# A change to a kernel

A Trainium2 kernel in raw Bass. Each change is traced through the code before it is run; then its result is given, and at the end why.

## The inputs

From the reference program:

~~~python
D_MODEL = 2048
BATCH = 1
SEQ = 512
DEPTH = 1
CHUNK = 64
D_MIX = D_MODEL
ATTN_WIDTH = D_MIX // 2
SSD_WIDTH = D_MIX - ATTN_WIDTH
ATTN_HEAD_DIM = 128
ATTN_Q_HEADS = ATTN_WIDTH // ATTN_HEAD_DIM
ATTN_KV_HEADS = 2
ROPE_THETA = 500000.0
ROPE_PARTIAL_DIV = 4
IDX_HEADS = 16
IDX_HEAD_DIM = 64
IDX_TOPK_MAX = 256
Q_BLOCK = 128
SSD_HEAD_DIM = 64
SSD_HEADS = SSD_WIDTH // SSD_HEAD_DIM
SSD_GROUPS = 4
SSD_HEADS_PER_GROUP = SSD_HEADS // SSD_GROUPS
SSD_STATE = 128
SSD_CONV = 4
SSD_CHUNK = CHUNK
SSD_XBC_WIDTH = SSD_WIDTH + 2 * SSD_GROUPS * SSD_STATE
DEEPNORM_ALPHA = (2.0 * DEPTH) ** 0.25
DEEPNORM_BETA = (8.0 * DEPTH) ** -0.25
LN_EPS = 1e-5
RMS_EPS = 1e-5
IN_WIDTHS = (
    ATTN_Q_HEADS * ATTN_HEAD_DIM,
    ATTN_KV_HEADS * ATTN_HEAD_DIM,
    ATTN_KV_HEADS * ATTN_HEAD_DIM,
    ATTN_WIDTH,
    IDX_HEADS * IDX_HEAD_DIM,
    IDX_HEAD_DIM,
    IDX_HEADS,
    SSD_WIDTH,
    SSD_XBC_WIDTH,
    SSD_HEADS,
)
IN_TOTAL = sum(IN_WIDTHS)
VALUE_COL = 2
def setup_inputs(seed=0):
    out = dict(first_inputs(seed))
    for name, value in second_inputs(seed + 1).items():
        if name != "x":
            out[name + "_2"] = value
    return out
def setup_inputs(seed=0):
    import zlib
    import numpy as np
    out = dict(_drawn_inputs(seed))
    spreads = {}
    factors = {'conv_b': 7.585,
     'ln_b': 3.834,
     'norm1_g_2': 5.291,
     'gm_norm_g_2': 8.0,
     'gm_bs_2': 4.269,
     'q_norm_g_2': 8.0,
     'k_norm_g_2': 8.0,
     'out_norm_g_2': 6.091,
     'norm2_g_2': 4.954,
     'b_group_2': 8.0,
     'b_route_2': 8.0}
    for name, (base, spread) in spreads.items():
        noise = np.random.default_rng([zlib.crc32(name.encode()), seed]).standard_normal(out[name].shape)
        drawn = base * np.exp(spread * noise) if base else spread * noise
        out[name] = __import__('jax').numpy.asarray(drawn.astype(out[name].dtype))
    for name, factor in factors.items():
        out[name] = (out[name] * factor).astype(out[name].dtype)
    return out
~~~

## The kernel

This version passes the check below. Parts that the changes do not touch are left out, as marked.

~~~python
import concourse.bass as bass
from concourse import mybir
from contextlib import ExitStack
import numpy as np
F32 = mybir.dt.float32
I32 = mybir.dt.int32
ALU = mybir.AluOpType
ACT = mybir.ActivationFunctionType
AX = mybir.AxisListType
P = 128
S = 512
D = 2048
TT = S // P
KD = D // P
BLK = 64
NE, NG, EPG, DE = 32, 4, 8, 256
NOVER = 16
NCOL = NE + NOVER + 2
# ... lines 19 to 28 left out
def host_constants():
# ... lines 30 to 40 left out
    parts = {
# ... lines 42 to 46 left out
        "neg_ones": -np.ones((P, P)),
        "ones": np.ones((P, P)),
        "late_chunk": ((p < 64) & (f >= 64)),
        "cos_a": cos_a, "sin_a": sin_a, "cos_i": cos_i, "sin_i": sin_i,
        "thresholds": np.broadcast_to((np.arange(8) * BLK).astype(np.float32)[None, :], (P, 8)),
        "block_no": np.broadcast_to(np.arange(BLK, dtype=np.float32)[None, :], (P, BLK)),
        "pick_no": (tok[:, None, :] + np.array([1.0, 1.0 + S])[None, :, None]).reshape(P, 2 * TT),
        "half_off": p // BLK - 2.0,
        "nowhere": 4.0 * S * 8 + 2.0 * p,
        "rank4": np.broadcast_to((4.0 - np.arange(4))[None, :], (P, 4)),
        "rank8": np.broadcast_to((8.0 - np.arange(8))[None, :], (P, 8)),
        "own32": (np.arange(32)[None, :] == p % 32),
    }
    at, cols, out = 0, {}, []
    for name, a in parts.items():
# ... lines 62 to 66 left out
CONST, COLS = host_constants()
# ... lines 68 to 70 left out
    def do(self, ins, sem=None, value=None):
# ... lines 72 to 80 left out
    def settle(self):
        self.eng.wait_ge(*self.last)
def program(nc, a, out):
    ctx = ExitStack()
    with ctx:
# ... lines 86 to 88 left out
        def sem(name):
            if name not in sems:
                sems[name] = ctx.enter_context(nc.semaphore(name))
            return sems[name]
# ... lines 93 to 96 left out
        RA = sb("RA", [P, 10240])
        RG = sb("RG", [P, 6144])
        cst = sb("cst", [P, CONST.shape[1]])
        C = {k: cst[:, i:j] for k, (i, j) in COLS.items()}
        ident = C["ident"]
# ... lines 102 to 122 left out
        after = RA[:, 9216:9344]
# ... lines 124 to 128 left out
        kiT = sb("kiT", [P, S])[:, :]
        V = RA[:, 1536:2560].rearrange("p (t e) -> p t e", t=TT)
        BIAS = [RA[:, 3072:3200], RA[:, 3200:3456], RA[:, 9216:9600], RA[:, 2560:3072]]
        R = [RA[:, b:b + 512] for b in (3584, 4096, 7680, 8192)]
# ... lines 133 to 145 left out
        T2 = RA[:, 4096:6144].rearrange("p (t e) -> p t e", t=TT)
        V2 = RA[:, 6144:8192].rearrange("p (t e) -> p t e", t=TT)
        SQ = RA[:, 8192:10240].rearrange("p (t e) -> p t e", t=TT)
# ... lines 149 to 155 left out
        def tri(part, j):
            return part[:, off[j]:off[j] + S - P * j]
# ... lines 158 to 166 left out
        xg = [RA[:, 2048 + 1024 * u:3072 + 1024 * u] for u in range(2)]
        xgx = [x.rearrange("p (q j) -> p j q", j=8) for x in xg]
        xgT = [RG[:, 4096 + 1024 * u:4096 + 1024 * (u + 1)].rearrange("p (j h s) -> p j h s", j=8, h=2) for u in range(2)]
        yb = [RA[:, 1024 * u:1024 * u + 1024] for u in range(2)]
# ... lines 171 to 181 left out
        BV = RA[:, 9728:9728 + 8 * NCOL].rearrange("p (m b) -> p m b", m=8)
# ... lines 183 to 206 left out
        nm = sb("nm", [P, 2, 4])
# ... lines 208 to 247 left out
        passed = RA[:, 6144:6200].rearrange("p (m n) -> p m n", n=7)
        over_of = RA[0:1, 8704:8704 + NOVER * NE].rearrange("p (b e) -> p b e", e=NE)
        spent = [x[:, :, :].rearrange("p t h -> p (t h)") for x in (dt_, dtA, nacum, tot)]
        nbk, bend = spent[2][:, 0:NE], spent[2][:, NE:2 * NE]
        own_e, rank_, full64, shift, slot, blk = (spent[3][:, 8 * n:8 * n + 8] for n in range(6))
        fsc = RA[:, 6200:6200 + NCOL]
        fgo = RA[:, 6250:6250 + NCOL]
        gi = spent[0][:, 0:NCOL].bitcast(I32)
        si = spent[1][:, 0:NCOL].bitcast(I32)
        blke = RA[0:1, 9216:9216 + NOVER]
        blki = sb("blki", [1, NOVER], I32)
        nbi = sb("nbi", [1, 1], I32)
        IDX = [sb(f"IDX{u}", [P, 1], I32) for u in range(2)]
        ODX = [sb(f"ODX{u}", [P, 1], I32) for u in range(2)]
        gates_d = nc.dram_tensor("gates_d", (2, D), F32, kind="Internal").ap()
        xn2_d = nc.dram_tensor("xn2_d", (S, D), F32, kind="Internal").ap()
        go_d = nc.dram_tensor("go_d", (P, NOVER + 2), I32, kind="Internal").ap()
        back_d = nc.dram_tensor("back_d", (P, NOVER + 2), I32, kind="Internal").ap()
        ys_d = nc.dram_tensor("ys_d", (2 * S, D), F32, kind="Internal").ap()
        w_in, w_out, w_in2, w_out2 = a["w_in"][0], a["w_out"][0], a["w_in_2"][0], a["w_out_2"][0]
        chunks = [("xbc", w_in, C_XBC + 512 * i, 512, 16, False) for i in range(4)]
        chunks += [("small", w_in, None, 96, 16, True)]
        chunks += [("z", w_in, C_Z + 512 * i, 512, 16, True) for i in range(2)]
        chunks += [("qi", w_in, C_QI + 512 * i, 512, 16, True) for i in range(2)]
        chunks += [("q", w_in, C_Q + 512 * i, 512, 16, True) for i in range(2)]
        chunks += [("kv", w_in, C_K, 512, 16, True)]
        chunks += [("za", w_in, C_ZA + 512 * i, 512, 16, False) for i in range(2)]
        chunks += [("out", w_out, 512 * i, 512, 16, True) for i in range(4)]
        chunks += [(k, w_in2, c, 512, 16, True) for k, c in (("q2", 1024), ("k2", 1536), ("v2", 2048), ("va", 512), ("ua", 0))]
        chunks += [("out2", w_out2, 512 * i, 512, 8, True) for i in range(4)]
        first = {}
        for n, ch in enumerate(chunks):
            first.setdefault(ch[0], n)
# ... lines 281 to 293 left out
        def plan_aux(key):
            plan(key, 4 + aux[0] % 4)
            aux[0] += 1
        def posts(c):
            kind = chunks[c][0]
            i = c - first[kind]
            if kind == "xbc":
                return [("T", c, j) for j in range(4)] if i < 3 else []
            if kind in ("q", "qi", "q2", "k2"):
                return [("T", c, j) for j in range(4)]
            return []
        MODSUM_AT = {(2, 10): 0, (5, 2): 1, (9, 4): 2, (13, 4): 3, (15, 4): 4}
        MODSUM = {18: 5}
        MODSTEPS = {0: 8, 1: 8, 2: 8, 3: 8, 8: 8, 11: 8, 14: 10, 15: 8, 16: 8}
        SSD_MODSTEPS = 8
        Z_AT = first["z"]
        SSD_FIRST = 7
        def at_step(t):
            return Z_AT + t // KD, t % KD
        KI_AT, CUM_AT = at_step(4), at_step(5)
        FRONT_AT = {at_step(SSD_FIRST + 2 * i): i for i in range(16)}
        BACK_AT = {at_step(SSD_FIRST + 2 + 2 * i): i for i in range(16)}
        GATED_AT = (first["qi"] + 1, 1)
        STAGES = [list(range(0, 18)), list(range(18, 27))]
        IX_AT = first["q"]
        IX = [(hd + u, i) for hd in range(0, IH, 2) for i in range(1, TT) for u in range(2)]
        TURN_QI_AT = (IX_AT, 4)
        INDEX_AT = {(IX_AT + (6 + n) // KD, (6 + n) % KD): range(4 * n, 4 * n + 4) for n in range(len(IX) // 4)}
        ZA_AT = first["za"]
        def att_step(t):
            return ZA_AT + t // KD, t % KD
        HALVES = [(g, i, hh) for g in range(KVH) for i in range(TT) for hh in range(2)]
        LOGITS_AT, TURN_AT, PV_AT = {}, {}, {}
        t = 4
        for u, (g, i, hh) in enumerate(HALVES):
            LOGITS_AT[t] = u
            for f in range(i // 2 + 1):
                TURN_AT[t + 2 + f] = (u, f)
            PV_AT[t + 3 + i // 2] = u
            t += 1 + i // 2
        KV_AT = att_step(3)
        SB_AT = first["va"]
        SCORES_AT, LOGA_AT, SUMS_AT, HEAD_AT, SPATIAL_AT = {1: 0, 7: 1, 13: 2, 19: 3}, {5: 0, 11: 1, 17: 2, 24: 3}, {7: 0, 13: 1, 19: 2, 26: 3}, {11: 0, 17: 1, 23: 2, 30: 3}, 31
        GATED2_AT = (first["out2"], 3)
        FOLD_AT = (first["out2"] + 1, 6)
        TURN_ROWS_AT = {(first["out2"] + 2, 2 + n): (2 * n, 2 * n + 1) for n in range(4)}
        LAST2 = first["out2"] + 3
        ATT_MODSTEPS = [1, 3, 5, 7, 9, 11, 13, 15, 21, 23, 25, 27, 29, 31]
        for kt in range(KD):
            plan_aux(("xT", kt))
        plan_aux("pack")
        def plan_inside(c):
            for kt in range(KD):
                if (c, kt) in MODSUM_AT:
                    plan_aux(("mod", MODSUM_AT[c, kt]))
                if (c, kt) == TURN_QI_AT:
                    for k in posts(IX_AT - 1):
                        plan_aux(k)
                for m in INDEX_AT.get((c, kt), ()):
                    hd, i = IX[m]
                    plan_aux(("IX", i, hd))
                if (c, kt) == KI_AT:
                    plan_aux(("T", first["small"], 0))
                if (c, kt) == CUM_AT:
                    plan_aux("cum")
# ... lines 359 to 367 left out
                if (c, kt) == GATED_AT:
                    for ct in range(8):
                        plan_aux(("ZT", ct))
                if (c, kt) == KV_AT:
                    for j in range(KVH):
                        plan_aux(("T", first["kv"], j))
                t = KD * (c - SB_AT) + kt
                if t in SUMS_AT:
                    plan(("O", SUMS_AT[t]), 7)
                if t in SCORES_AT:
                    for j in range(3):
                        plan(("Z", SCORES_AT[t], j), 4 + j)
                if t in HEAD_AT:
                    plan(("yT", HEAD_AT[t]), 7)
                if t == SPATIAL_AT:
# ... lines 383 to 396 left out
                if t in LOGITS_AT:
                    for r in range(2):
                        plan(("S", LOGITS_AT[t], r), 4 + r)
        for n, stage in enumerate(STAGES):
            for c in stage:
                for j in range(4):
                    plan(("P", c, j), j)
                plan_inside(c)
                if c in MODSUM:
                    plan_aux(("mod", MODSUM[c]))
                if c > stage[0] and c != IX_AT:
                    for k in posts(c - 1):
                        plan_aux(k)
            for k in posts(stage[-1]):
                plan_aux(k)
            if n == 0:
                for tt in range(TT):
                    for q in range(4):
                        plan_aux(("hT", tt, q))
                plan_aux("wsT")
            if n == 1:
# ... lines 418 to 424 left out
                plan("slots", 4)
        bank_full = [sem(f"bank_full{i}") for i in range(8)]
        bank_free = [sem(f"bank_free{i}") for i in range(8)]
        def filled(eng, key):
            b, n = use[key]
            eng.wait_ge(bank_full[b], n + 1)
            return ps[b]
        def freed(key):
            b, n = use[key]
            return bank_free[b], n + 1
# ... lines 435 to 444 left out
        LAST_OUT, FIRST_IN = first["out"] + 3, first["q2"]
# ... lines 446 to 451 left out
        def _(sp):
# ... lines 453 to 465 left out
            by_k = lambda x, v: x[v * D:(v + 3) * D].rearrange("(v p k) -> p v k", v=3, k=KD)
            by_half = lambda x, v: x[v * D:(v + 1) * D].rearrange("(h q j) -> q h j", h=2, j=8)
# ... lines 468 to 471 left out
            SMALL.append((bmod[:, 5, :], a["b_mod_2"][5 * D:6 * D].rearrange("(p k) -> p k", k=KD)))
            SMALL.append((lmod[:, 5, :], a["mod_layer_2"][0, 5 * D:6 * D].rearrange("(p k) -> p k", k=KD)))
# ... lines 474 to 487 left out
            for c, q in loads:
# ... lines 489 to 502 left out
                if (c, q) == (first["out2"] + 1, 1):
                    filled(sp, ("P", first["ua"], 3))
                    expert_piece(0)
                    expert_piece(1)
                if (c, q) == (first["out2"] + 2, 1):
# ... lines 508 to 534 left out
            with sp.Fori(0, NOVER // 2) as i:
                with sp.If(i * 2 < over):
                    for u in range(2):
                        e = sp.value_load(blki[0:1, bass.ds(i * 2 + u, 1)], min_val=0, max_val=NE - 1)
# ... lines 539 to 545 left out
            for tt in range(TT):
                for k in range(2):
                    sp.dma_start(picked[tt][k], ys_d[k * S + tt * P:k * S + (tt + 1) * P, :]).then_inc(sem(f"picked_landed{tt}"), 16)
        @block.gpsimd
        def _(pool):
# ... lines 551 to 557 left out
            for s in range(6 * KD):
# ... lines 559 to 577 left out
                pool.dma_start(mring[:, s % 2, :], wm[:, kt, v * D:(v + 1) * D]).then_inc(mod_landed[s % 2], 16)
# ... lines 579 to 583 left out
                part = slice(1024 * h, 1024 * h + 1024)
                pool.dma_start(WR[:, 8 * h:8 * h + 8, 0:4], a["w_group_2"][0, part].rearrange("(q j) n -> q j n", j=8)).then_inc(sem("router_landed"), 16)
                pool.dma_start(WR[:, 8 * h:8 * h + 8, 4:36], a["w_route_2"][0, part].rearrange("(q j) n -> q j n", j=8)).then_inc(sem("router_landed"), 16)
            xn2_rows = xn2_d.rearrange("t (h d) -> (t h) d", h=2)
            ys_rows = ys_d.rearrange("t (h d) -> (t h) d", h=2)
            def gather(w, index):
                pool.indirect_dma_start(out=xg[w], out_offset=None, in_=xn2_rows, in_offset=bass.IndirectOffsetOnAxis(ap=index, axis=0),
                                        bounds_check=2 * S - 1, oob_is_err=False).then_inc(sem(f"xg_landed{w}"), 16)
            def scatter(w, index):
                pool.indirect_dma_start(out=ys_rows, out_offset=bass.IndirectOffsetOnAxis(ap=index, axis=0), in_=yb[w], in_offset=None,
                                        bounds_check=4 * S - 1, oob_is_err=False).then_inc(sem(f"y_stored{w}"), 16)
            pool.wait_ge(sem("xg_zero"), 2)
            pool.wait_ge(sem("xn_stored"), 16 * TT)
            pool.wait_ge(sem("tables_ready"), 1)
            gather(0, gi[:, 0:1])
            gather(1, gi[:, 1:2])
            pool.dma_start(go_d, gi[:, NE:NCOL]).then_inc(sem("over_stored"), 16)
            pool.dma_start(back_d, si[:, NE:NCOL]).then_inc(sem("over_stored"), 16)
            for b in range(NE):
                pool.wait_ge(sem("t_done"), b + 1)
                gather(b % 2, gi[:, b + 2:b + 3])
# ... lines 605 to 609 left out
            with pool.Fori(0, NOVER // 2) as i:
                with pool.If(i * 2 < over):
                    for u in range(2):
                        pool.dma_start(IDX[u][:, :], go_d[:, bass.ds(i * 2 + (u + 2), 1)], allow_slow_non_contiguous=True).then_inc(sem(f"id_landed{u}"), 16)
                        pool.dma_start(ODX[u][:, :], back_d[:, bass.ds(i * 2 + u, 1)], allow_slow_non_contiguous=True).then_inc(sem(f"od_landed{u}"), 16)
# ... lines 615 to 623 left out
        def _(pe):
# ... lines 625 to 660 left out
            def logits(u):
                g, i, hh = HALVES[u]
                nk = (i + 1) * P
                if u == 0:
                    for j in range(KVH):
                        pe.wait_ge(*freed(("T", first["kv"], j)))
                for r in range(2):
                    key = ("S", u, r)
# ... lines 669 to 682 left out
            def zbank(h, j):
                bk = ps[use["Z", h, (0, 1, 2, 1)[j]][0]]
                return bk[:, 384:512] if j == 3 else bk[:, 0:S - P * j]
            def scores(h):
                if h == 0:
                    for jj in range(4):
                        pe.wait_ge(*freed(("T", first["q2"], jj)))
                        pe.wait_ge(*freed(("T", first["k2"], jj)))
                for j in range(3):
                    claim(("Z", h, j))
                for j in (0, 1, 3, 2):
                    ins = nc.tensor.matmul(zbank(h, j), kT2[:, h, j * P:(j + 1) * P], qT2[:, h, j * P:S], start=j != 3, stop=True, skip_group_check=True)
                    if j != 1:
                        full(ins, ("Z", h, (0, 1, 2, 1)[j]))
            def log_a(h):
                pe.wait_ge(sem("fail_ready"), h + 1)
                for j in (0, 1, 3, 2):
                    bk = zbank(h, j)
                    n = S - P * j
                    for jj in range(j, 4):
                        nc.tensor.matmul(bk[:, (jj - j) * P:n], C["neg_from"] if jj == j else C["neg_ones"], tri(SPall, jj),
                                         start=False, stop=False, skip_group_check=True)
                    ins = nc.tensor.matmul(bk[:, 0:P], ident, C["not_before"], start=False, stop=True, skip_group_check=True)
                    ins.then_inc(sem("log_a_ready"), 1)
            def values(h):
                pe.wait_ge(sem("a_ready"), h + 1)
                bk = claim(("O", h))
                for i in range(TT):
                    for j in range(i + 1):
                        ins = nc.tensor.matmul(bk[:, i * P:(i + 1) * P], tri(ATall, j)[:, (i - j) * P:(i - j + 1) * P], V2[:, j, h * P:(h + 1) * P],
                                               start=j == 0, stop=j == i)
                full(ins, ("O", h))
# ... lines 715 to 721 left out
            def beside(c, kt):
                t = KD * (c - SB_AT) + kt
                if t in SUMS_AT:
                    values(SUMS_AT[t])
                if t in SCORES_AT:
                    scores(SCORES_AT[t])
                if t in LOGA_AT:
                    log_a(LOGA_AT[t])
                if t in HEAD_AT:
                    h = HEAD_AT[t]
                    pe.wait_ge(sem("head_ready"), h + 1)
                    transposes(("yT", h), [Y[:, tt, 512 + h * P:512 + (h + 1) * P] for tt in range(TT)])
                if t == SPATIAL_AT:
# ... lines 735 to 739 left out
                if (c, kt) == FOLD_AT:
                    bk = claim("fold")
                    pe.wait_ge(sem("shift_folded"), 1)
                    full(nc.tensor.matmul(bk[:, 0:36], C["ones"], wsh, start=True, stop=True), "fold")
                for k in TURN_ROWS_AT.get((c, kt), ()):
                    pe.wait_ge(sem("part_ready"), 8)
                    transposes(("hR", k), [Hh[:, tt, 0, k, :] for tt in range(TT)])
                if (c, kt) in MODSUM_AT:
                    mod_sum(MODSUM_AT[c, kt])
                if (c, kt) == TURN_QI_AT:
                    post(IX_AT - 1)
                if (c, kt) in INDEX_AT:
                    index_scores(INDEX_AT[c, kt])
                if (c, kt) == KI_AT:
                    pe.wait_ge(sem("ki_ready"), 1)
                    transposes(("T", first["small"], 0), [TK[:, tt, :] for tt in range(TT)])
                if (c, kt) == CUM_AT:
# ... lines 757 to 765 left out
                if (c, kt) == KV_AT:
                    pe.wait_ge(sem("rope_ready"), first["kv"] - first["qi"] + 1)
                    for j in range(KVH):
                        transposes(("T", first["kv"], j), [T[:, tt, j * P:(j + 1) * P] for tt in range(TT)])
# ... lines 770 to 774 left out
                if t in LOGITS_AT:
                    logits(LOGITS_AT[t])
            def project(c):
# ... lines 778 to 780 left out
                for kt in range(kk):
# ... lines 782 to 784 left out
                    if c == first["out2"]:
# ... lines 786 to 868 left out
            def mod_sum(v):
                bk = claim(("mod", v))
                pe.wait_ge(mod_ready, v + 1)
                for n in range(4):
                    rhs = macc_halves[:, :, 256 * n:256 * n + 256] if v in (3, 4) else macc[:, 512 * n:512 * n + 512]
                    ins = nc.tensor.matmul(bk[32 * n:32 * n + 32, :], C["ones"][:, 0:32], rhs, start=True, stop=True)
                full(ins, ("mod", v))
            def post(c):
                kind = chunks[c][0]
                i = c - first[kind]
                for key in posts(c):
                    j = key[2]
                    if kind == "xbc":
                        pe.wait_ge(sem("silu_done"), 4 * i + j + 1)
                        src = SL[:, j, :] if i < 2 else bfm[:, j, :]
                        transposes(key, [src[:, tt * P:(tt + 1) * P] for tt in range(TT)])
                    elif kind in ("q2", "k2"):
                        pe.wait_ge(sem("norm_ready"), 2 if kind == "k2" else 1)
                        transposes(key, [T2[:, tt, j * P:(j + 1) * P] for tt in range(TT)])
                    else:
                        pe.wait_ge(sem("rope_ready"), c - first["qi"] + 1)
                        transposes(key, [T[:, tt, j * P:(j + 1) * P] for tt in range(TT)])
# ... lines 891 to 898 left out
            def step_sums():
# ... lines 900 to 902 left out
                nc.tensor.matmul(bk[:, 0:64], C["upto"], flat, start=True, stop=True)
                full(nc.tensor.matmul(bk[:, 64:128], C["ones"], flat, start=True, stop=True), "cum")
            def stage(n):
                for c in STAGES[n]:
# ... lines 907 to 915 left out
                        project(c)
                    if c == 0:
                        pe.wait_ge(small_landed, 16 * N_SMALL)
                        transposes("pack", [packrow[0:102, :]])
                    if c in MODSUM:
                        mod_sum(MODSUM[c])
                    if c > STAGES[n][0] and c != IX_AT:
                        post(c - 1)
                post(STAGES[n][-1])
            def turn_x(kt):
                transposes(("xT", kt), [Hx[:, tt, kt, :] for tt in range(TT)])
            pe.wait_ge(sem("ident_landed"), 16)
            pe.wait_ge(x_landed, 16 * TT)
            for kt in range(4):
                turn_x(kt)
            stage(0)
            stage(1)
# ... lines 933 to 945 left out
            nc.tensor.matmul(bk[:, 0:P], C["before"], EM.rearrange("p t e -> p (t e)"), start=True, stop=False, skip_group_check=True)
            for s in range(TT):
                ins = nc.tensor.matmul(bk[:, (s + 1) * NE:P + NE].rearrange("p (t e) -> p t e", e=NE), C["ones"],
                                       EM[:, s, :].unsqueeze(1).to_broadcast([P, TT - s, NE]), start=False, stop=s == TT - 1, skip_group_check=True)
            full(ins, "rank")
            bk = claim("slots")
            pe.wait_ge(sem("onehots_ready"), 1)
            for m in range(8):
                ins = nc.tensor.matmul(bk[:, 0:NCOL], OS[:, m, :], BV[:, m, :], start=m == 0, stop=m == 7)
            full(ins, "slots")
            pe.wait_ge(sem("tables_ready"), 1)
            def turn(w, landed, taken):
                pe.wait_ge(sem(f"xg_landed{w}"), landed)
# ... lines 959 to 1021 left out
        def _(act):
            st = Steps(act, sem("act_done"))
            def fn(dst, src, func, s=None, v=None, **kw):
                st.do(nc.scalar.activation(dst, src, func, **kw), s, v)
            for tt in range(TT):
                act.dma_start(H[:, tt, :], a["x"][0, tt * P:(tt + 1) * P, :]).then_inc(x_landed, 16)
            for kt in range(1, KD, 2):
                bk = filled(act, ("xT", kt))
                fn(X[:, kt, :], bk[:, :], ACT.Copy, *freed(("xT", kt)))
            act.wait_ge(small_landed, 16 * N_SMALL)
            fn(csil[:, :], ccol[:, :], ACT.Silu, sem("csil_ready"))
            def take_post(c):
                kind = chunks[c][0]
                i = c - first[kind]
                for key in posts(c):
                    j = key[2]
                    bk = filled(act, key)
                    if kind == "xbc":
                        src = bk[:, :].rearrange("p (t e) -> p t e", t=TT)
                        dst = xs[:, :, (4 * i + j) * P:(4 * i + j + 1) * P] if i < 2 else btm[:, :, j * P:(j + 1) * P]
                        fn(dst, src, ACT.Copy, *freed(key))
                    elif kind == "q":
                        fn(qT[:, 4 * i + j, :], bk[:, :], ACT.Copy, *freed(key))
                    elif kind == "qi":
                        fn(qiT[:, 4 * i + j, :], bk[:, :], ACT.Copy, *freed(key))
                    elif kind == "q2":
                        fn(qT2[:, j, :], bk[:, :], ACT.Copy, *freed(key), scale=pack[:, 102:103])
                    elif kind == "k2":
                        fn(kT2[:, j, :], bk[:, :], ACT.Copy, *freed(key), scale=pack[:, 97:98])
            def work(c):
                kind = chunks[c][0]
                i = c - first[kind]
                for j in range(4):
                    key = ("P", c, j)
                    if kind == "xbc":
                        if j == 0 and c > 0:
                            take_post(c - 1)
                        act.wait_ge(sem("conv_done"), 4 * i + j + 1)
                        dst = SL[:, j, :] if i < 2 else (bfm if i == 2 else cfm)[:, j, :]
                        fn(dst, CV[:, j % 2, :], ACT.Silu, sem("silu_done"))
                    elif kind == "z":
                        fn(Z[:, j, i * 512:(i + 1) * 512], filled(act, key)[:, :], ACT.Silu, *freed(key))
                    elif kind == "small":
                        fn(SM[:, j, :], filled(act, key)[:, 0:96], ACT.Copy, *freed(key))
                    elif kind in ("q", "kv", "qi"):
                        bk = filled(act, key)
                        if kind == "kv":
                            fn(V[:, j, :], bk[:, 256:512], ACT.Copy)
                        fn(T[:, j, :], bk[:, :], ACT.Copy, *freed(key))
                    elif kind == "za":
                        if i:
                            act.wait_ge(sem("attended"), j + 1)
                        fn(ZA[j], filled(act, key)[:, :], ACT.Silu, *freed(key))
                    elif kind in ("va", "ua"):
                        fn((VA if kind == "va" else UA)[:, j, :], filled(act, key)[:, :], ACT.Gelu, *freed(key))
                    elif kind in ("q2", "k2"):
                        bk = filled(act, key)
                        fn(T2[:, j, :], bk[:, :], ACT.Copy)
                        fn(SQ[:, j, :], bk[:, :], ACT.Square, *freed(key))
                    elif kind == "out2":
                        if i == 2 and j == 0:
                            for k in range(1, 8, 2):
                                fn(XP[:, k, :], filled(act, ("hR", k))[:, :], ACT.Copy, *freed(("hR", k)))
                        square_part(i, j)
                    elif kind == "v2":
                        fn(V2[:, j, :], filled(act, key)[:, :], ACT.Copy, *freed(key))
                if kind in ("small", "q", "kv", "qi", "va", "q2", "k2", "ua"):
                    st.settle()
                    act.sem_inc(sem("copied"), 1)
                if kind in ("q2", "k2"):
                    act.wait_ge(sem("mean_ready"), ("q2", "k2").index(kind) + 1)
                    fn(rs[:, 0:16], rs[:, 0:16], ACT.Sqrt, sem("root_ready"))
            def square_part(i, j):
                act.wait_ge(sem("part_ready"), 4 * i + j + 1)
                fn(junk, H[:, j, i * 512:(i + 1) * 512], ACT.Square, accum_out=ss[:, 4 * j + i:4 * j + i + 1])
                st.settle()
                act.sem_inc(sem("part_squared"), 1)
            def take_rows(tt):
# ... lines 1100 to 1103 left out
                fn(XS[tt % 2][:, 0:4, :], bk[:, :].rearrange("p (j t) -> p j t", j=4), ACT.Copy, *freed(key))
# ... lines 1105 to 1109 left out
            def scale_row(tt):
# ... lines 1111 to 1113 left out
                fn(XNs[tt], H[:, tt, :], ACT.Copy, scale=rs[:, 16 + tt:17 + tt])
                st.settle()
                store_row(tt)
            def last_rows():
# ... lines 1118 to 1132 left out
                fn(LTs[0:36, :], filled(act, "LT")[0:36, :], ACT.Copy, sem("logits_act"))
                act.wait_ge(sem("row_scaled"), 1)
                store_row(3)
                for u in range(2):
                    fn(xg[u], C["ones"][:, 0:1].to_broadcast([P, 1024]), ACT.Copy, sem("xg_zero"), scale=0.0)
# ... lines 1138 to 1153 left out
            def steps_upto(i):
# ... lines 1155 to 1157 left out
                for r in range(SR):
                    h = 4 * g + r
                    fn(Mt[i % 3][:, r, :], C["upto"], ACT.Copy, scale=dtA[:, c, h:h + 1])
                st.settle()
                act.sem_inc(sem("steps_ready"), 1)
            def squares(i):
                c, g = divmod(i, SG)
                act.wait_ge(sem("gate_done"), c + 1)
                fn(sqj, Z[:, c, g * 256:(g + 1) * 256], ACT.Square, accum_out=ss[:, i:i + 1])
                st.settle()
                act.sem_inc(sem("ms_summed"), 1)
            def ssd_first():
                key = ("T", first["small"], 0)
                fn(kiT, filled(act, key)[:, :], ACT.Copy, *freed(key))
# ... lines 1172 to 1182 left out
            def take_gated():
                for ct in range(8):
                    fn(M[:, 8 + ct, :], filled(act, ("ZT", ct))[:, :], ACT.Copy, *freed(("ZT", ct)), scale=pack[:, 80 + ct:81 + ct])
            def take_keys():
                for j in range(KVH):
                    key = ("T", first["kv"], j)
                    fn(kT[:, j, :], filled(act, key)[:, :], ACT.Copy, *freed(key))
            def take_probs(u, f):
# ... lines 1191 to 1196 left out
                fn(PT[u % 2][:, 2 * f:2 * f + n, :], bk[:, 0:256 * n].rearrange("p (k n) -> p k n", k=n), ACT.Copy, *freed(key))
            def exps(u):
# ... lines 1199 to 1201 left out
                for r in range(2):
                    p = Pb[u % 2][:, r, 0:nk]
                    fn(p, p, ACT.Exp, bias=nm[:, u % 2, r:r + 1], accum_out=sm[:, u % 2, r:r + 1])
# ... lines 1205 to 1214 left out
            def weigh(h):
                if h:
                    filled(act, ("O", h - 1))
                for j, made in ((0, 1), (1, 3), (3, 3), (2, 4)):
                    act.wait_ge(sem("log_a_ready"), 4 * h + made)
                    bk = ps[use["Z", h, (0, 1, 2, 1)[j]][0]]
                    src = bk[:, 384:512] if j == 3 else bk[:, 0:S - P * j]
# ... lines 1222 to 1227 left out
            def take_head(h):
                key = ("yT", h)
                ct = (h + 4) % 8
                fn(yT[:, h, :], filled(act, key)[:, :], ACT.Copy, *freed(key), scale=pack[:, 88 + ct:89 + ct])
# ... lines 1232 to 1245 left out
            def stage(n):
                for c in STAGES[n]:
# ... lines 1248 to 1250 left out
                    if c == SB_AT:
                        store_gates()
                        soften(0)
                        weigh(0)
                        soften(1)
                        head_root(0)
                        weigh(1)
                        take_head(0)
                        soften(2)
                        head_root(1)
                        work(c)
                        weigh(2)
                        take_head(1)
                        va_root()
                        continue
                    if c == SB_AT + 1:
                        soften(3)
# ... lines 1268 to 1274 left out
                        work(c)
                        gated2()
                        continue
                    if chunks[c][0] == "xbc":
                        for j in range(4):
                            key = ("P", c, j)
                            fn(RAW[:, j, :], filled(act, key)[:, :], ACT.Copy, *freed(key))
# ... lines 1282 to 1293 left out
                    for kt in range(KD):
                        t = KD * (c - ZA_AT) + kt
                        if (c, kt) == KV_AT:
                            take_keys()
                        if t in TURN_AT:
                            take_probs(*TURN_AT[t])
                        if t in LOGITS_AT:
                            exps(LOGITS_AT[t])
                            if LOGITS_AT[t] == 15:
                                load_rows()
                    if c == IX_AT + 1:
                        index_relu(c)
                    if c > STAGES[n][0] and chunks[c][0] != "xbc":
                        take_post(c - 1)
                    if c == IX_AT:
# ... lines 1309 to 1311 left out
                    work(c)
# ... lines 1313 to 1318 left out
                take_post(STAGES[n][-1])
            stage(0)
# ... lines 1321 to 1328 left out
            def square_row(tt):
# ... lines 1330 to 1333 left out
                fn(XR[tt], H[:, tt, :], ACT.Square, sem("squares_done"), accum_out=ss[:, tt:tt + 1])
            def normal_row(tt):
# ... lines 1336 to 1338 left out
                fn(XR[tt], H[:, tt, :], ACT.Copy, sem("xn_tile"), scale=ss[:, 8 + tt:9 + tt])
# ... lines 1340 to 1358 left out
            stage(1)
# ... lines 1360 to 1363 left out
            def copy_gu(u):
                nc.scalar.activation(GUs[u], ps[2][:, 0:256], ACT.Copy).then_inc(sem("gu_copied"), 1)
            def silu_gate(u):
                nc.scalar.activation(SGt[u], ps[3][:, 0:256].rearrange("p (m x s) -> p m x s", m=2, x=2)[:, :, 0, :], ACT.Silu).then_inc(sem("silu_gate"), 1)
# ... lines 1368 to 1382 left out
            for u in range(2):
                act.wait_ge(sem(f"y_stored{u}"), pairs * 16 + 8 * NE)
                act.wait_ge(sem(f"xg_landed{u}"), pairs * 16 + (8 * NE + 16))
# ... lines 1386 to 1391 left out
        def _(dve):
            v = nc.vector
            st = Steps(dve, sem("dve_done"))
            def tt_(dst, x, y, op, s=None, n=None):
                st.do(v.tensor_tensor(dst, x, y, op), s, n)
            def ts(dst, x, s1, s2, op0, op1=None, s=None, n=None):
                if op1 is None:
                    st.do(v.tensor_scalar(dst, x, s1, None, op0), s, n)
                else:
                    st.do(v.tensor_scalar(dst, x, s1, s2, op0, op1), s, n)
            def stt(dst, x, sc, y, op0, op1, s=None, n=None):
                st.do(v.scalar_tensor_tensor(out=dst, in0=x, scalar=sc, in1=y, op0=op0, op1=op1), s, n)
# ... lines 1404 to 1406 left out
            def mod_steps(n):
                for _ in range(n):
# ... lines 1409 to 1411 left out
                    if kt == 0:
                        if s:
                            filled(dve, ("mod", vec - 1))
                        ts(macc, mring[:, s % 2, :], csil[:, kt:kt + 1], None, ALU.mult, s=mod_used)
                    else:
                        st.settle()
                        stt(macc, mring[:, s % 2, :], csil[:, kt:kt + 1], macc, ALU.mult, ALU.add, s=mod_used)
# ... lines 1419 to 1422 left out
            def mod_take(vec):
                key = ("mod", vec)
                bk = filled(dve, key)
                if vec in (3, 4):
                    shape = "p (h b j) -> p h b j"
                    own = per(C["own32"].unsqueeze(1).to_broadcast([P, 2, 32]), [P, 2, 32, 8])
                    modm = macc[:, 0:S].rearrange(shape, h=2, j=8)
# ... lines 1430 to 1432 left out
                else:
                    modm = macc[:, 0:S].rearrange("p (b k) -> p b k", k=KD)
                    tt_(modm, bk[:, :].rearrange("p (b k) -> p b k", k=KD), per(C["own32"], [P, 32, KD]), ALU.mult, *freed(key))
# ... lines 1436 to 1442 left out
            def time_steps():
                ts(after, C["upto"], -1.0, 1.0, ALU.mult, ALU.add)
                tt_(dtx[:, :, :], SM[:, :, 80:96], dtb[:, :].unsqueeze(1).to_broadcast([P, TT, 16]), ALU.add)
                st.settle()
                ts(dmx[:, :, :], dtx[:, :, :], 0.0, None, ALU.max)
                stt(dna[:, :, :], dtx[:, :, :], -1.0, dtx[:, :, :], ALU.mult, ALU.min, s=sem("dt_in"))
# ... lines 1449 to 1451 left out
                stt(dtA[:, :, :], dt_[:, :, :], -1.0, ea[:, :].unsqueeze(1).to_broadcast([P, TT, 16]), ALU.mult, ALU.mult, s=sem("dtA_ready"))
            def take_sums():
                bk = filled(dve, "cum")
                ts(nacum[:, :, :].rearrange("p t h -> p (t h)"), bk[:, 0:64], -1.0, None, ALU.mult)
# ... lines 1456 to 1458 left out
            def index_sums():
                for m, (hd, i) in enumerate(IX):
# ... lines 1461 to 1466 left out
                    if hd == 0:
                        ts(BIAS[i], r, w, None, ALU.mult, s=sem("relu_used"))
                    else:
                        dve.wait_ge(sem("relu_used"), IX.index((hd - 1, i)) + 1)
                        stt(BIAS[i], r, w, BIAS[i], ALU.mult, ALU.add, s=sem("relu_used"))
            def choose():
                ts(BIAS[0], C["late_chunk"], NEG, None, ALU.mult)
# ... lines 1474 to 1478 left out
                for i in range(1, TT):
                    diag = BIAS[i][:, i * P:(i + 1) * P]
                    step(i, v.scalar_tensor_tensor(out=diag, in0=C["late_chunk"], scalar=OUT_OF_REACH, in1=diag, op0=ALU.mult, op1=ALU.add))
# ... lines 1482 to 1491 left out
            def shift_row(tt):
                st.do(v.bn_aggr(mv[:, tt, :], bst[:, tt, :, :].rearrange("p c s -> p (c s)")))
                st.settle()
                ts(rs[:, tt:tt + 1], mv[:, tt, 1:2], 1e-5, None, ALU.add)
# ... lines 1496 to 1498 left out
                stt(mv[:, tt, 0:1], mv[:, tt, 0:1], -1.0, rs[:, tt:tt + 1], ALU.mult, ALU.mult, s=sem("shift_ready"))
# ... lines 1500 to 1505 left out
            def mean_row(tt):
                dve.wait_ge(sem("squares_done"), tt + 1)
                inv_mean(rs[:, 4 + tt:5 + tt], ss[:, tt:tt + 1], D, 1e-6, sem("msq_ready"))
# ... lines 1509 to 1567 left out
            def work(c):
# ... lines 1569 to 1593 left out
                elif kind in ("q", "kv", "qi"):
                    dve.wait_ge(sem("copied"), c - first["qi"] + 2)
# ... lines 1596 to 1653 left out
            def mean_row2(tt):
# ... lines 1655 to 1657 left out
                inv_mean(rs[:, 16 + tt:17 + tt], ss[:, 16 + tt:17 + tt], D, 1e-6, sem("row_mean"))
            def last_rows(c):
# ... lines 1660 to 1672 left out
                ts(XNs[3], H[:, 3, :], rs[:, 19:20], None, ALU.mult, s=sem("row_scaled"))
# ... lines 1674 to 1721 left out
            def logits(u):
# ... lines 1723 to 1733 left out
                ts(nm[:, u % 2, 0:2], mx[:, u % 2, 0:2], -1.0, None, ALU.mult, s=sem("max_ready"))
# ... lines 1735 to 1776 left out
            def softplus(h):
# ... lines 1778 to 1780 left out
                for j in range(4):
                    part = tri(SPall, j)[:, 0:P]
                    tt_(part, part, C["before"], ALU.mult)
# ... lines 1784 to 1800 left out
            def va_mean():
                dve.wait_ge(sem("copied"), 9)
                tt_(SQ, VA, VA, ALU.mult)
                st.settle()
                st.do(v.tensor_reduce(ss[:, 0:16], SQ[:, :, :].rearrange("p t (h d) -> p (t h) d", d=P), AX.X, ALU.add))
# ... lines 1806 to 1813 left out
            def gate_spatial():
                dve.wait_ge(sem("copied"), 10)
                for tt in range(TT):
                    key = ("SPG", tt)
                    bk = filled(dve, key)
                    for g in range(4):
                        cols = slice(g * P, (g + 1) * P)
                        stt(Y[:, tt, cols], bk[:, cols], pack[:, 98 + g:99 + g], UA[:, tt, cols], ALU.add, ALU.mult,
# ... lines 1822 to 1825 left out
                tt_(SQ, ya, ya, ALU.mult)
                st.settle()
                st.do(v.tensor_reduce(ss[:, 0:16], SQ[:, :, :].rearrange("p t (h d) -> p (t h) d", d=P), AX.X, ALU.add))
# ... lines 1829 to 1836 left out
            def stage(n):
                for c in STAGES[n]:
# ... lines 1839 to 1885 left out
                    if c == IX_AT:
# ... lines 1887 to 1891 left out
                    else:
                        work(c)
                    if chunks[c][0] == "small":
                        time_steps()
                    if c == IX_AT:
                        choose()
            stage(0)
            stage(1)
# ... lines 1900 to 1912 left out
            tt_(r4[:, :, :], gl, per(gm1[:, :], [P, TT, 4]), ALU.subtract)
            tt_(oh[:, :, :], gl, per(gm1[:, :], [P, TT, 4]), ALU.is_equal, sem("group_in"))
            def first_of(onehot, scratch_max, width):
                rank = C["rank4" if width == 4 else "rank8"].unsqueeze(1).to_broadcast([P, TT, width])
# ... lines 1917 to 1921 left out
                tt_(onehot, onehot, per(scratch_max, [P, TT, width]), ALU.is_equal)
# ... lines 1923 to 1935 left out
            tt_(o1[:, :, :], el[:, :, :], per(e1v[:, :], [P, TT, 8]), ALU.is_equal)
            first_of(o1[:, :, :], tmx[:, :], 8)
            stt(el[:, :, :], o1[:, :, :], OUT_OF_REACH, el[:, :, :], ALU.mult, ALU.add)
# ... lines 1939 to 1941 left out
            tt_(o2[:, :, :], el[:, :, :], per(e2v[:, :], [P, TT, 8]), ALU.is_equal)
            first_of(o2[:, :, :], tmx[:, :], 8)
            tt_(e2v[:, :], e2v[:, :], e1v[:, :], ALU.subtract, sem("pair_in"))
# ... lines 1945 to 1950 left out
            tt_(prod, E12, C["block_no"][:, 0:NE].unsqueeze(1).unsqueeze(1).to_broadcast([P, 2, TT, NE]), ALU.mult)
# ... lines 1952 to 1957 left out
            tt_(cnt, per(bk[:, P:P + NE], [P, NE, 7]), C["thresholds"][:, 1:8].unsqueeze(1).to_broadcast([P, NE, 7]), ALU.is_gt, *freed("rank"))
# ... lines 1959 to 1963 left out
            tt_(passed, per(rank_[:, :], [P, 8, 7]), C["thresholds"][:, 1:8].unsqueeze(1).to_broadcast([P, 8, 7]), ALU.is_ge)
            st.do(v.tensor_tensor_scan(bend[:, :], C["ones"][:, 0:NE], nbk[:, :], 0.0, ALU.mult, ALU.add))
            st.settle()
            st.do(v.tensor_reduce(full64[:, :], passed, AX.X, ALU.add))
            tt_(nbk[:, :], bend[:, :], nbk[:, :], ALU.subtract)
            st.settle()
            stt(slot[:, :], full64[:, :], -float(BLK), rank_[:, :], ALU.mult, ALU.add)
            stt(nbk[:, :], nbk[:, :], NE - 1.0, C["block_no"][:, 0:NE], ALU.add, ALU.subtract)
            st.settle()
            tt_(OS.rearrange("p m (h s) -> p m h s", h=2), slot[:, :].unsqueeze(2).unsqueeze(2).to_broadcast([P, 8, 2, BLK]),
                C["block_no"].unsqueeze(1).unsqueeze(1).to_broadcast([P, 8, 2, BLK]), ALU.is_equal)
# ... lines 1975 to 1980 left out
            stt(blk[:, :], full64[:, :], 1.0, shift[:, :], ALU.min, ALU.mult)
            st.settle()
            tt_(blk[:, :], blk[:, :], own_e[:, :], ALU.add)
            st.settle()
            tt_(BV, per(blk[:, :], [P, 8, NCOL]), C["block_no"][:, 0:NCOL].unsqueeze(1).to_broadcast([P, 8, NCOL]), ALU.is_equal)
            st.settle()
            tt_(BV, BV, per(C["pick_no"], [P, 8, NCOL]), ALU.mult, sem("onehots_ready"))
            bk = filled(dve, "slots")
            ts(fsc, bk[:, 0:NCOL], 0.0, C["nowhere"], ALU.is_equal, ALU.mult)
            ts(fgo, bk[:, 0:NCOL], S + 0.5, -2.0 * S, ALU.is_gt, ALU.mult)
            st.settle()
            stt(fsc, bk[:, 0:NCOL], 2.0, fsc, ALU.mult, ALU.add, *freed("slots"))
            dve.wait_ge(*freed("slots"))
            stt(gi[:, :], fsc, C["half_off"], fgo, ALU.add, ALU.add)
            ts(si[:, :], fsc, C["half_off"], None, ALU.add)
            st.settle()
            dve.sem_inc(sem("tables_ready"), 1)
            tt_(over_of, bend[0:1, :].unsqueeze(1).to_broadcast([1, NOVER, NE]), per(C["block_no"][0:1, 0:NOVER], [1, NOVER, NE]), ALU.is_le)
            st.settle()
            st.do(v.tensor_reduce(blke[:, :], over_of, AX.X, ALU.add))
            st.settle()
            ts(blke[:, :], blke[:, :], NE - 1.0, None, ALU.min)
# ... lines 2003 to 2008 left out
            ts(wa[:, :], e2v[:, :], 1.0, None, ALU.add)
# ... lines 2010 to 2018 left out
            def take_turned(w, taken):
                for n in range(2):
                    part = slice(4 * n, 4 * n + 4)
                    ins = v.tensor_tensor(xmul[:, part], ps[n][:, :].rearrange("p (j h s) -> p j h s", j=4, h=2),
                                          per(by_chunk(G2[:, :])[:, part], [P, 4, 2, BLK]), ALU.mult)
                ins.then_inc(sem("t_taken"), 1)
                dve.wait_ge(sem("t_taken"), taken)
                v.tensor_tensor(xgT[w], xmul, per(by_chunk(MV[:, 3, :]), [P, 8, 2, BLK]), ALU.add).then_inc(sem("xt_ready"), 1)
# ... lines 2027 to 2029 left out
            def take_y(u):
                for n in range(2):
                    part = slice(n * 512, (n + 1) * 512)
                    ins = v.tensor_tensor(yb[u][:, part], ps[4 + n][:, :], gate2[:, part], ALU.mult)
# ... lines 2034 to 2036 left out
            for b in range(NE):
# ... lines 2038 to 2045 left out
                if b >= 2:
                    dve.wait_ge(sem(f"y_stored{u}"), 16 * (b // 2))
                take_y(u)
            over = dve.value_load(nbi[0:1, 0:1], min_val=0, max_val=NOVER - 1)
            with dve.Fori(0, NOVER // 2) as i:
                with dve.If(i * 2 < over):
                    for u in range(2):
# ... lines 2053 to 2058 left out
                        dve.wait_ge(sem(f"y_stored{u}"), i * 16 + 8 * NE)
                        take_y(u)
            for tt in range(TT):
                dve.wait_ge(sem(f"picked_landed{tt}"), 32)
                row = H[:, tt, :]
                stt(row, picked[tt][0], wa[:, tt:tt + 1], row, ALU.mult, ALU.add)
                st.settle()
                stt(row, picked[tt][1], wb[:, tt:tt + 1], row, ALU.mult, ALU.add, s=sem("out_ready"))
# ... lines 2067 to 2070 left out
def kernel(**inputs):
# ... lines 2072 to 2075 left out
    for name in _INS:
        arr = np.ascontiguousarray(inputs[name])
        arrays[f"in_{name}"] = arr
        args[name] = nc.dram_tensor(f"in_{name}", arr.shape, mybir.dt.from_np(arr.dtype), kind="ExternalInput").ap()
    arrays["in_const"] = CONST
    args["const"] = nc.dram_tensor("in_const", CONST.shape, F32, kind="ExternalInput").ap()
    out = nc.dram_tensor("out_0", (1, S, D), F32, kind="ExternalOutput").ap()
# ... lines 2083 to 2085 left out
~~~

## The check

Each version is built for the chip and then run in the instruction-level simulator with its race detector on. The run must end, and the outputs must be finite and agree with the reference within bounds. A version can fail by a data race, a semaphore race, a deadlock, NaN or inf, wrong values, a read of memory that it has not written, or a refusal by the build. The simulator fills memory that was never written with NaN and refuses most reads of bytes that still belong to an earlier tile.

## Change 1, to the kernel above

~~~diff
--- before.py
+++ after.py
@@ -52,7 +52,7 @@
         "block_no": np.broadcast_to(np.arange(BLK, dtype=np.float32)[None, :], (P, BLK)),
         "pick_no": (tok[:, None, :] + np.array([1.0, 1.0 + S])[None, :, None]).reshape(P, 2 * TT),
         "half_off": p // BLK - 2.0,
-        "nowhere": 4.0 * S * 8 + 2.0 * p,
+        "nowhere": 4.0 * S + p - (p // BLK - 2.0),
         "rank4": np.broadcast_to((4.0 - np.arange(4))[None, :], (P, 4)),
         "rank8": np.broadcast_to((8.0 - np.arange(8))[None, :], (P, 8)),
         "own32": (np.arange(32)[None, :] == p % 32),
@@ -251,6 +251,7 @@
         nbk, bend = spent[2][:, 0:NE], spent[2][:, NE:2 * NE]
         own_e, rank_, full64, shift, slot, blk = (spent[3][:, 8 * n:8 * n + 8] for n in range(6))
         fsc = RA[:, 6200:6200 + NCOL]
+        fso = RA[:, 6300:6300 + NCOL]
         fgo = RA[:, 6250:6250 + NCOL]
         gi = spent[0][:, 0:NCOL].bitcast(I32)
         si = spent[1][:, 0:NCOL].bitcast(I32)
@@ -263,7 +264,7 @@
         xn2_d = nc.dram_tensor("xn2_d", (S, D), F32, kind="Internal").ap()
         go_d = nc.dram_tensor("go_d", (P, NOVER + 2), I32, kind="Internal").ap()
         back_d = nc.dram_tensor("back_d", (P, NOVER + 2), I32, kind="Internal").ap()
-        ys_d = nc.dram_tensor("ys_d", (2 * S, D), F32, kind="Internal").ap()
+        ys_d = nc.dram_tensor("ys_d", (2 * S + BLK, D), F32, kind="Internal").ap()
         w_in, w_out, w_in2, w_out2 = a["w_in"][0], a["w_out"][0], a["w_in_2"][0], a["w_out_2"][0]
         chunks = [("xbc", w_in, C_XBC + 512 * i, 512, 16, False) for i in range(4)]
         chunks += [("small", w_in, None, 96, 16, True)]
@@ -587,11 +588,11 @@
             xn2_rows = xn2_d.rearrange("t (h d) -> (t h) d", h=2)
             ys_rows = ys_d.rearrange("t (h d) -> (t h) d", h=2)
             def gather(w, index):
-                pool.indirect_dma_start(out=xg[w], out_offset=None, in_=xn2_rows, in_offset=bass.IndirectOffsetOnAxis(ap=index, axis=0),
-                                        bounds_check=2 * S - 1, oob_is_err=False).then_inc(sem(f"xg_landed{w}"), 16)
+                pool.indirect_dma_start(out=xg[w], out_offset=None, in_=xn2_rows,
+                                        in_offset=bass.IndirectOffsetOnAxis(ap=index, axis=0)).then_inc(sem(f"xg_landed{w}"), 16)
             def scatter(w, index):
-                pool.indirect_dma_start(out=ys_rows, out_offset=bass.IndirectOffsetOnAxis(ap=index, axis=0), in_=yb[w], in_offset=None,
-                                        bounds_check=4 * S - 1, oob_is_err=False).then_inc(sem(f"y_stored{w}"), 16)
+                pool.indirect_dma_start(out=ys_rows, out_offset=bass.IndirectOffsetOnAxis(ap=index, axis=0),
+                                        in_=yb[w], in_offset=None).then_inc(sem(f"y_stored{w}"), 16)
             pool.wait_ge(sem("xg_zero"), 2)
             pool.wait_ge(sem("xn_stored"), 16 * TT)
             pool.wait_ge(sem("tables_ready"), 1)
@@ -1986,13 +1987,17 @@
             st.settle()
             tt_(BV, BV, per(C["pick_no"], [P, 8, NCOL]), ALU.mult, sem("onehots_ready"))
             bk = filled(dve, "slots")
-            ts(fsc, bk[:, 0:NCOL], 0.0, C["nowhere"], ALU.is_equal, ALU.mult)
+            ts(fso, bk[:, 0:NCOL], 0.0, C["nowhere"], ALU.is_equal, ALU.mult)
             ts(fgo, bk[:, 0:NCOL], S + 0.5, -2.0 * S, ALU.is_gt, ALU.mult)
             st.settle()
-            stt(fsc, bk[:, 0:NCOL], 2.0, fsc, ALU.mult, ALU.add, *freed("slots"))
+            stt(fsc, bk[:, 0:NCOL], 2.0, fso, ALU.mult, ALU.add, *freed("slots"))
             dve.wait_ge(*freed("slots"))
-            stt(gi[:, :], fsc, C["half_off"], fgo, ALU.add, ALU.add)
+            tt_(fgo, fgo, fso, ALU.subtract)
+            st.settle()
+            stt(fgo, fsc, C["half_off"], fgo, ALU.add, ALU.add)
             ts(si[:, :], fsc, C["half_off"], None, ALU.add)
+            st.settle()
+            ts(gi[:, :], fgo, 0.0, None, ALU.max)
             st.settle()
             dve.sem_inc(sem("tables_ready"), 1)
             tt_(over_of, bend[0:1, :].unsqueeze(1).to_broadcast([1, NOVER, NE]), per(C["block_no"][0:1, 0:NOVER], [1, NOVER, NE]), ALU.is_le)
~~~

### Trace

1. Hunks in order.
 - `"nowhere"` becomes `4.0 * S + p - (p // BLK - 2.0)`; this is a host constant with one column.
 - New view `fso = RA[:, 6300:6300 + NCOL]`, which is 50 fp32 columns, 6300 to 6349.
 - `ys_d` grows from (1024, 2048) to (1088, 2048).
 - `gather` and `scatter` lose `bounds_check` and `oob_is_err=False`. They touch `xg`, `yb`, `xn2_rows`, `ys_rows`, `xg_landed{w}` and `y_stored{w}`.
 - Vector table block: `fso` holds the empty-slot term. `fgo` gets two extra updates, `gi` comes from a `max` with 0, and two `st.settle()` calls are added.

2. What does a filled slot give? `pick_no` holds tok+1 for the first pick and tok+1+512 for the second, so the slots bank holds v in 1..1024, or 0 when no pick landed. For v > 0, `fso` = 0 and `fsc` = 2v. `si` = 2v + h - 2 = 2(v-1) + h, with h = p // 64. v = 1, h = 0 gives row 0. v = 1024, h = 1 gives 2047, the last real row of `ys_rows`. The filled scatter addresses are unchanged.

3. What does an empty slot give to the scatter? `fso` = `nowhere` = 2048 + p - half_off, so `si` = 2048 + p. p = 0 gives 2048, p = 64 gives 2112 and p = 127 gives 2175. `ys_rows` now has 2 * 1088 = 2176 rows, so 2175 is the last legal row. No access leaves the tensor. Inside one DMA the 128 indices differ, so the rule on unique destination rows holds per instruction.

4. What does the gather get? `fgo` starts as 0 or -1024, then loses `fso`, then gains `fsc + half_off`.
 - Empty: `fsc` - `fso` = 0, so the value is -2 for h = 0 and -1 for h = 1. The `max` gives row 0.
 - v = 1: 0 or 1.
 - v = 512: 1022 or 1023, and v > 512.5 is false.
 - v = 513: 1024 + h - 1024 = h.
 - v = 1024: 1022 + h.
 `xn2_rows` has 1024 rows, so every read is inside. An empty slot now loads row 0, which `xn_stored` at 64 guarantees is written. The previously skipped rows held zeros or older rows; now they are finite too. Repeated source rows are only reads.

5. Is the new Vector chain ordered? `fso` and `fgo` are written, then `st.settle()`. `stt(fsc, ..., fso, ...)` increments `bank_free` of slots and `dve.wait_ge(*freed("slots"))` waits for it. `tt_(fgo, fgo, fso, ...)` follows, then a settle, then `stt(fgo, fsc, C["half_off"], fgo, ...)` and `si`, a settle, `gi`, a settle, and `sem_inc(sem("tables_ready"), 1)`. Each read of a fresh value has a wait between, which is what the Trainium skill's VectorE page asks for on a same-engine read after write. The second settle also covers the `fgo` write, because the later `si` step is the one waited on in a FIFO engine. Values stay below 2^24 and convert to int32 exactly. `tensor_scalar` with one [P,1] pointer and one immediate follows forms already present.

6. Do the 50 columns of `fso` collide? Printed neighbours are `passed` 6144 to 6199, `fsc` 6200 to 6249 and `fgo` 6250 to 6299. `over_of` starts at 8704, `blke` at 9216 and `BV` at 9728. `V2` and `T2` spans are dead by this phase. The places of `OS`, `E12`, `prod` and `cnt` are in omitted lines, so a clash there can be neither shown nor excluded. `fso` is written before it is read, and its last read precedes `tables_ready`.

7. Do different scatters now share bytes? Block b sends each empty slot of partition p to row 2048 + p, whatever b is. Routing makes 512 * 2 = 1024 picks over 32 experts, 32 per expert on average against 64 slots, and `slot` fills each block from 0. So the upper slots of most blocks are empty. For example, an expert with 30 picks and one with 35 both send slots 35 to 63 of each half to the same rows, 2083 to 2111 and 2147 to 2175. Before the change such indices lay past `bounds_check` and wrote nothing, and the filled rows of two blocks are disjoint.

8. What orders two scatters? For the first trips, block 0 stores from `yb[0]` on `y_stored0` and block 1 from `yb[1]` on `y_stored1`. In DVE the wait is `if b >= 2: dve.wait_ge(sem(f"y_stored{u}"), 16 * (b // 2))`. At b = 2, u = 0, it demands 16 of `y_stored0`, so block 0 is done; block 1 is not mentioned. At b = 17, u = 1, `y_stored1` must reach 128, which covers block 15, not block 16. At b = 31 it covers block 29, not block 30. In the overflow loop `y_stored{u} >= i * 16 + 8 * NE` is again per parity. Neighbouring blocks therefore have no printed wait between their stores.

9. Does the shared Pool queue close it? Per the Trainium skill's DMA page, two DMAs on one engine start in order, but a later one does not prove an earlier one's write has landed, and nothing orders the 16 engines; only the full completion count does. So the queue does not order the two trash writes. The scatter call sites, lines 605 to 609 and 615 to 623, are left out; a wait on the other parity could sit there, though double buffering with two semaphores gives no sign of one.

10. Does the overlap damage values? Rows 2048 and up of `ys_rows` lie in `ys_d[1024]` and past it, while `picked` reads stop before k * 512 + 512 = 1024. Nobody reads the trash, so the numbers stay right. The fault is purely write against write in DRAM.

11. Weighing: addresses, table arithmetic and Vector ordering all close. The one thing left is the unordered write of the same dump rows by neighbouring scatters, new with this change and reached from block 1 on for any ordinary routing. The forecast is a data race on `ys_d`. The doubts are the omitted Pool waits and how the detector treats indirect writes on one queue; if either orders them, the version should pass.

Verdict before the run: it fails with a data race (chance of passing: 40 in 100).

### Result

The version failed with a data race.

~~~text
RaceCondition: Single-core race (core 0)
WRITE(ys_d) without proper synchronization with prior op WRITE(ys_d) that updates y_stored0 to 16, but this WRITE only waited on y_stored0 >= 0. Both are SDMA packets (numbered per (queue, engine) ring, over the whole run, in the order their producers registered them): prior is packet #107 on SWDGE queue 0 (qPoolDynamic) engine 0; current is packet #109 on SWDGE queue 0 (qPoolDynamic) engine 0: same ring (engine 0), but no packet from #107 up to (not including) #109 carries DMB or WB, and a bit on the later packet itself orders nothing before it. Remedy: DMB or WB on the earlier packet (or one [cut]
Prior Instruction I-793 :  PL DMACopy out=[dt.float32@ys_d_set:[[1024, 2176], [1, 1024]]] in=[dt.float32@RA_set:[[10240, 128], [1, 1024]], dt.int32@dtA_set:[[64, 128], [1, 1]], R[Pool_last_index_791]] queue=qPoolDynamic mode=Copy oob_is_err=True cce_op=AluOpType.bypass single_packet=False ant_dge_precooked=False  update:S[y_stored0]+=16
Current Instruction I-801 :  PL DMACopy out=[dt.float32@ys_d_set:[[1024, 2176], [1, 1024]]] in=[dt.float32@RA_set+1024:[[10240, 128], [1, 1024]], dt.int32@dtA_set+1:[[64, 128], [1, 1]], R[Pool_last_index_799]] queue=qPoolDynamic mode=Copy oob_is_err=True cce_op=AluOpType.bypass single_packet=False ant_dge_precooked=False  update:S[y_stored1]+=16
~~~

## Trying a fix

Steps 7 to 9 found it: prior I-793 (`dtA_set`, packet #107, `y_stored0`) and current I-801 (`dtA_set+1`, packet #109, `y_stored1`) write shared dump rows, and I-801 waited only `y_stored0 >= 0`. The remedy text is cut. Separate dump rows per column need no ordering, overflow columns included.

~~~diff
--- before.py
+++ after.py
@@ -265,5 +265,5 @@
         go_d = nc.dram_tensor("go_d", (P, NOVER + 2), I32, kind="Internal").ap()
         back_d = nc.dram_tensor("back_d", (P, NOVER + 2), I32, kind="Internal").ap()
-        ys_d = nc.dram_tensor("ys_d", (2 * S + BLK, D), F32, kind="Internal").ap()
+        ys_d = nc.dram_tensor("ys_d", (2 * S + NCOL * BLK, D), F32, kind="Internal").ap()
         w_in, w_out, w_in2, w_out2 = a["w_in"][0], a["w_out"][0], a["w_in_2"][0], a["w_out_2"][0]
         chunks = [("xbc", w_in, C_XBC + 512 * i, 512, 16, False) for i in range(4)]
@@ -1988,5 +1988,7 @@
             tt_(BV, BV, per(C["pick_no"], [P, 8, NCOL]), ALU.mult, sem("onehots_ready"))
             bk = filled(dve, "slots")
-            ts(fso, bk[:, 0:NCOL], 0.0, C["nowhere"], ALU.is_equal, ALU.mult)
+            ts(fso, C["block_no"][:, 0:NCOL], 2.0 * BLK, C["nowhere"], ALU.mult, ALU.add)
+            st.settle()
+            stt(fso, bk[:, 0:NCOL], 0.0, fso, ALU.is_equal, ALU.mult)
             ts(fgo, bk[:, 0:NCOL], S + 0.5, -2.0 * S, ALU.is_gt, ALU.mult)
             st.settle()
~~~

An empty slot of column m now goes to row 2048 + 128m + p, so no two scatters share a row. The largest index is 2048 + 128 * 49 + 127 = 8447, the last of 8448 rows. `fsc - fso` still cancels, so gathers stay in bounds. SBUF does not grow; `ys_d` grows to 4224 rows. The remaining risks are a clash of `fso` with a left-out view and how the detector bounds indirect writes; both look small. Chance of passing: 86 in 100.

The patched version passed the check.

The run confirms that dump rows of their own per column end the race, and that `fso` at its place disturbs no checked output; the patched version was not run on a chip. It cures the fault and adds no wait between scatters. It costs DRAM, as `ys_d` has 4224 rows instead of 1088, and one more Vector instruction with its settle. That every scatter takes a column of its own rests partly on left-out call sites; the message shows it for columns 0 and 1. The printed loads from `back_d` reach table column 47, so the dump rows of columns 48 and 49 look spare.

## Why change 1 failed

The deciding rule is in the Trainium skill's DMA page: descriptors of one queue start in order, but a later one may finish its write first, so a kernel orders two writes to the same bytes by waiting for the first one's full completion count.

Before the change no such order was needed. An empty slot's `si` started at 16382 (16384 plus the -2 of `half_off`), above `4 * S - 1`, so `bounds_check` with `oob_is_err=False` skipped it, and the filled rows of different blocks are disjoint.

On a chip the outputs would not suffer: `picked` reads `ys_d` only up to row 1023, whose second half is `ys_rows` 2047, so either write order is harmless. Only the checker objects (not run on a chip).

The trace in hindsight. Steps 7 and 8 decided it, and both hold: all blocks share rows 2048 + p, and the printed waits are per parity. Recounts agree: slots 35 to 63 give rows 2083 to 2111 and 2147 to 2175; at b = 17 the wait of 128 covers block 15; at b = 31 the 240 covers block 29.

Step 9 left open a Pool wait in omitted lines; the message settles it for the first two scatters. It also settles that the checker compares indirect writes on one queue. Step 6's placement doubt about `fso` rested on omitted lines; the patched version keeps `fso` at the same columns and passed, so no clash showed.

To carry over. When a scatter's skipped out-of-range indices are turned into real dump rows, check whether two scatters in flight can name the same row: rows that nobody reads still need distinct addresses per in-flight scatter, or a completion wait, to pass this race check.
